# A change to a kernel

A Trainium2 kernel in Tile. Each change is traced through the code before it is run; then its result is given, and at the end why.

## The inputs

From the reference program:

~~~python
D_MODEL = 1024
BATCH = 1
SEQ = 256
DEPTH = 2
N_HEADS = 16
N_KV_HEADS = 4
HEAD_DIM = D_MODEL // N_HEADS
GROUP = N_HEADS // N_KV_HEADS
QKV_DIM = (N_HEADS + 2 * N_KV_HEADS) * HEAD_DIM
ROT_DIM = HEAD_DIM // 4
ROPE_THETA = 500000.0
MOBA_BLOCK = 256
MOBA_TOPK = 3
MOBA_QCHUNK = 16
SWA_WINDOW = 128
D_FF = 3584
N_EXPERTS = 8
TOP_K = 2
PLE_DIM = 256
LN_EPS = 1e-5
N_EVEN = (DEPTH + 1) // 2
N_ODD = DEPTH // 2
kernel_name = "moba_swa_sink_deepnorm_moe_hybrid"
_drawn_inputs = setup_inputs
def setup_inputs(seed: int = 0) -> dict:
    key = jax.random.key(seed)
    ks = jax.random.split(key, 20)
    f32 = jnp.float32
    beta = (8.0 * DEPTH) ** -0.25
    def nrm(k, shape, fan_in, scale=1.0):
        return jax.random.normal(k, shape, f32) * (scale * fan_in ** -0.5)
    x = jax.random.normal(ks[0], (BATCH, SEQ, D_MODEL), f32)
    p = jax.random.normal(ks[1], (DEPTH, BATCH, SEQ, PLE_DIM), f32)
    positions = jnp.broadcast_to(jnp.arange(SEQ, dtype=jnp.int32)[None, :], (BATCH, SEQ))
    w_qkv = nrm(ks[2], (DEPTH, D_MODEL, QKV_DIM), D_MODEL)
    w_o = nrm(ks[3], (DEPTH, N_HEADS * HEAD_DIM, D_MODEL), N_HEADS * HEAD_DIM, beta)
    ln_mix_g = 1.0 + 0.05 * jax.random.normal(ks[4], (DEPTH, D_MODEL), f32)
    ln_mix_b = 0.02 * jax.random.normal(ks[5], (DEPTH, D_MODEL), f32)
    ln_ffn_g = 1.0 + 0.05 * jax.random.normal(ks[6], (DEPTH, D_MODEL), f32)
    ln_ffn_b = 0.02 * jax.random.normal(ks[7], (DEPTH, D_MODEL), f32)
    sinks = 0.5 * jax.random.normal(ks[8], (N_ODD, N_HEADS), f32)
    w_ffn_gate = nrm(ks[9], (N_EVEN, D_MODEL, D_FF), D_MODEL)
    w_ffn_up = nrm(ks[10], (N_EVEN, D_MODEL, D_FF), D_MODEL)
    w_ffn_down = nrm(ks[11], (N_EVEN, D_FF, D_MODEL), D_FF, beta)
    w_router = nrm(ks[12], (N_ODD, D_MODEL, N_EXPERTS), D_MODEL)
    w_exp_gate = nrm(ks[13], (N_ODD, N_EXPERTS, D_MODEL, D_FF), D_MODEL)
    w_exp_up = nrm(ks[14], (N_ODD, N_EXPERTS, D_MODEL, D_FF), D_MODEL)
    w_exp_down = nrm(ks[15], (N_ODD, N_EXPERTS, D_FF, D_MODEL), D_FF, beta)
    w_ple_proj = nrm(ks[16], (DEPTH, PLE_DIM, D_MODEL), PLE_DIM, 0.5)
    w_ple_gate = nrm(ks[17], (DEPTH, D_MODEL, D_MODEL), D_MODEL)
    return {"x": x, "p": p, "positions": positions, "w_qkv": w_qkv, "w_o": w_o,
            "ln_mix_g": ln_mix_g, "ln_mix_b": ln_mix_b, "ln_ffn_g": ln_ffn_g, "ln_ffn_b": ln_ffn_b,
            "sinks": sinks, "w_ffn_gate": w_ffn_gate, "w_ffn_up": w_ffn_up, "w_ffn_down": w_ffn_down,
            "w_router": w_router, "w_exp_gate": w_exp_gate, "w_exp_up": w_exp_up, "w_exp_down": w_exp_down,
            "w_ple_proj": w_ple_proj, "w_ple_gate": w_ple_gate}
def setup_inputs(seed=0):
    import zlib
    import numpy as np
    out = dict(_drawn_inputs(seed))
    spreads = {}
    factors = {'sinks': 8.0}
    for name, (base, spread) in spreads.items():
        noise = np.random.default_rng([zlib.crc32(name.encode()), seed]).standard_normal(out[name].shape)
        drawn = base * np.exp(spread * noise) if base else spread * noise
        out[name] = __import__('jax').numpy.asarray(drawn.astype(out[name].dtype))
    for name, factor in factors.items():
        out[name] = (out[name] * factor).astype(out[name].dtype)
    return out
~~~

## The kernel

This version passes the check below. Parts that the changes do not touch are left out, as marked.

~~~python
import math
from contextlib import ExitStack, contextmanager
import numpy as np
import concourse.bass as bass
import concourse.tile as tile
from concourse import mybir
from concourse._compat import with_exitstack
from concourse.masks import make_identity
F32 = mybir.dt.float32
F32R = mybir.dt.float32r
BF16 = mybir.dt.bfloat16
I32 = mybir.dt.int32
# ... lines 13 to 17 left out
P = 128
D = 1024
S = 256
NT = S // P
KD = D // P
NH, NKV, DH = 16, 4, 64
NQ = NH * DH
NK = NKV * DH
QKV = NQ + 2 * NK
# ... lines 27 to 29 left out
DFF = 3584
NE = 8
PLE = 256
DEPTH = 2
EPS = 1e-5
ALPHA = (2.0 * DEPTH) ** 0.25
NEG = -1e30
# ... lines 37 to 67 stand in the diff
    const = ctx.enter_context(tc.tile_pool(name="const", bufs=1))
    act = ctx.enter_context(tc.tile_pool(name="act", bufs=1))
    wraw = ctx.enter_context(tc.tile_pool(name="wraw", bufs=1))
    whl = ctx.enter_context(tc.tile_pool(name="whl", bufs=1))
    ps = ctx.enter_context(tc.tile_pool(name="ps", bufs=1, space=PSUM))
    def acc_bank(name):
        return ps.tile([P, CB], F32, tag="acc", bufs=4, name=name)
    def gu_bank(name):
        return ps.tile([P, CB], F32, tag="gu", bufs=2, name=name)
    def tr_bank(name):
        return ps.tile([P, CB], F32, tag="tr", bufs=2, name=name)
# ... lines 79 to 113 stand in the diff
        pool, tag, size = ring_slot("hl")
        hi = pool.tile([P, 2048], F32R, tag=tag + "hi", bufs=size, name=f"hi_{name}")
        lo = pool.tile([P, 2048], F32R, tag=tag + "lo", bufs=size, name=f"lo_{name}")
        n = nk * cols
        pieces = [slice(i * piece, (i + 1) * piece) for i in range(n // piece)]
# ... lines 119 to 137 stand in the diff
        nc.tensor.matmul(o, xl, wh, start=False, stop=stop)
    def split_psum(hi, lo, src):
        nc.scalar.activation(hi, src, AF.Copy)
        nc.vector.tensor_tensor(lo, src, hi.bitcast(F32), op=ALU.subtract)
    @contextmanager
    def in_order(engines=("PE", "DVE", "Activation", "Pool")):
# ... lines 144 to 146 left out
        for e in engines:
            last = None
            for ins in traced[start:]:
                if ins.engine == getattr(mybir.EngineType, e):
                    if last is not None:
                        tc.add_manual_dep(ins, last.name, mybir.DependencyInfo(
# ... lines 153 to 155 left out
    for t in range(NT):
        x.append(act.tile([P, D], F32, tag=f"x{t}", name=f"x_in{t}"))
# ... lines 158 to 186 left out
    def rope_tables():
# ... lines 188 to 208 left out
        src = ang
        for n, cc in ((kh, c1), (kl, c1), (kh, c2), (kl, c2), (kk, c3)):
            nc.vector.scalar_tensor_tensor(r, n, -cc, src, op0=ALU.mult, op1=ALU.add)
            src = r
# ... lines 213 to 215 left out
        nc.vector.tensor_scalar(sinn[:, :, 0, :], sinn[:, :, 1, :], -1.0, None, op0=ALU.mult)
        nc.vector.tensor_scalar(kk, r, -1.0, None, op0=ALU.mult)
        nc.vector.tensor_tensor(kk, kk, r, op=ALU.max)
        nc.vector.tensor_scalar(kk, kk, -1.0, math.pi / 2, op0=ALU.mult, op1=ALU.add)
        nc.scalar.activation(cosd[:, :, 0, :], kk, AF.Sin)
        nc.vector.tensor_copy(cosd[:, :, 1, :], cosd[:, :, 0, :])
    def transposed(xt, t, name, bank=None):
        hi, lo = x_parts(t, name)
        for h in range(2):
            transpose_half(xt, hi, lo, h, (bank or tr_bank)(f"pt_{name}{t}{h}"))
        return hi, lo
    def x_parts(t, name):
        return [act.tile([P, KD, P], F32R, tag=f"xT{s}", bufs=2, name=f"xT{s}_{name}{t}") for s in "hl"]
    def transpose_half(xt, hi, lo, h, pt):
        for k in range(4):
            nc.tensor.transpose(pt[:, k * P:(k + 1) * P], xt[:, (4 * h + k) * P:(4 * h + k + 1) * P], ident)
# ... lines 232 to 242 stand in the diff
    def ln_stats(st, z, c):
        nc.vector.bn_stats(st[:, c, :], z[:, c * CB:(c + 1) * CB])
    def ln_scale(st, mv):
        nc.vector.bn_aggr(mv[:, 0:2], st.rearrange("p a b -> p (a b)"))
        nc.vector.tensor_scalar(mv[:, 2:3], mv[:, 1:2], EPS, None, op0=ALU.add)
        nc.gpsimd.tensor_tensor(mv[:, 3:4], mv[:, 2:3], mhalf, op=ALU.pow)
    def ln_center(z, xo, mv, lg, cs):
        nc.vector.scalar_tensor_tensor(xo[:, cs], z[:, cs], mv[:, 0:1], lg[:, cs], op0=ALU.subtract, op1=ALU.mult)
    def ln_shift(xo, mv, lb, cs):
        nc.vector.scalar_tensor_tensor(xo[:, cs], xo[:, cs], mv[:, 3:4], lb[:, cs], op0=ALU.mult, op1=ALU.add)
    halves = [slice(c * CB, (c + 1) * CB) for c in range(2)]
    def layer_norm(z, lg, lb, xo, t):
        st, mv = ln_tiles(t)
        for c in range(2):
            ln_stats(st, z, c)
        ln_scale(st, mv)
        for cs in halves:
            ln_center(z, xo, mv, lg, cs)
            ln_shift(xo, mv, lb, cs)
    def new_x(t, name):
        return act.tile([P, D], F32, tag=f"x{t}", name=f"{name}{t}")
    def ple_operands(i):
# ... lines 265 to 267 left out
        for t in range(NT):
            pt = tr_bank(f"plt{i}{t}")
# ... lines 270 to 273 left out
    def ple_proj(i, pT, unit):
        wh, wl = unit
        pj = {}
        for t in range(NT):
            for c in range(2):
                b = acc_bank(f"pj{i}{t}{c}")
                for k in range(2):
                    cs = slice(c * CB, (c + 1) * CB)
# ... lines 282 to 286 left out
    def mixer(i, x, xT, rest=None):
        odd = i % 2 == 1
        with tc.tile_pool(name=f"mix{i}", bufs=1, reuse_waits="tile") as mp:
            wq, wo = a["w_qkv"], a["w_o"]
            kT = []
            for h in range(2):
                b = xring.tile([P, 2, 2, 2, S], F32R, tag="xraw", bufs=2, name=f"kT{h}")
                kT.append((b[:, 0], b[:, 1]))
            kzb = xring.tile([P, 2048], F32, tag="xhi", bufs=1, name="kz")
# ... lines 296 to 298 left out
            qTb = xring.tile([P, NT, 2, 4, P], F32R, tag="xlo", bufs=1, name="qT")
            v = mp.tile([P, NT, NK], F32, name="v")
            for t in range(NT):
                nc.gpsimd.memset(kz[t], 0.0)
            if odd:
                sk = mp.tile([P, NH], F32, name="sk")
# ... lines 305 to 311 stand in the diff
                    wh, wl = us[k // 4]
                    mm3(b, xT[t][0][:, k, :], xT[t][1][:, k, :], wh[:, k % 4, :], wl[:, k % 4, :],
                        k == 0, k == KD - 1)
                return b
            def rope(xv, nh, t, name):
                tmp = rtmp[:, t]
                r = xv[:, :, 0:ROT].rearrange("p h (a d) -> p h a d", a=2)
                for s in range(2):
                    nc.vector.tensor_tensor(
                        tmp[:, :nh, s, :], r[:, :, 1 - s, :],
                        sinn[:, t, None, s, :].to_broadcast([P, nh, HALF]), op=ALU.mult)
                for s in range(2):
                    nc.vector.tensor_tensor(
                        r[:, :, s, :], r[:, :, s, :],
                        cosd[:, t, None, s, :].to_broadcast([P, nh, HALF]), op=ALU.mult)
                nc.vector.tensor_tensor(r, r, tmp[:, :nh], op=ALU.add)
            def keys(t, kv):
                nc.vector.tensor_copy(kz[t][:, :, DH:2 * DH], kv[:, 0:NK].rearrange("p (g d) -> p g d", g=NKV))
                nc.scalar.activation(v[:, t, :], kv[:, NK:2 * NK], AF.Copy)
                rope(kz[t][:, :, DH:2 * DH], NKV, t, "k")
            def key_parts(h):
                kTh, kTl = kT[h]
                for t in range(NT):
                    pt = tr_bank(f"kt{i}{h}{t}")
                    for gg in range(2):
                        for b in range(2):
                            c0 = DH if b == 0 else 0
                            nc.tensor.transpose(pt[:, (2 * gg + b) * P:(2 * gg + b + 1) * P],
                                                kz[t][:, 2 * h + gg, c0:c0 + P], ident)
# ... lines 341 to 349 stand in the diff
                rope(q, 8, t, "q")
                qTh, qTl = qTb[:, t, 0], qTb[:, t, 1]
                pt = tr_bank(f"qt{i}{h}{t}")
                for pr in range(4):
                    nc.tensor.transpose(pt[:, pr * P:(pr + 1) * P],
                                        q[:, 2 * pr:2 * pr + 2, :].rearrange("p h d -> p (h d)"), ident)
                split_psum(qTh, qTl, pt.rearrange("p (k t) -> p k t", k=4))
                qT[h, t] = qTh, qTl
            def scores(h, t, bank, pool):
                nkey = (t + 1) * P
                hb = CB // nkey
                qTh, qTl = qT[h, t]
                kTh, kTl = kT[h]
                sb = pool(f"s{i}{h}{t}{bank}")
                mask = m_own if t == 0 else m_two[i].rearrange("p a k -> p (a k)")
                npair = hb // 2
                for pp in range(npair):
                    pr = bank * npair + pp
                    g = pr // 2
                    o = sb[:, pp * 2 * nkey:(pp + 1) * 2 * nkey].rearrange("p (b k) -> p b k", b=2)
                    nc.tensor.matmul(o, qTh[:, pr, :], kTh[:, g, :, 0:nkey], start=pp == 0, stop=False)
                    nc.tensor.matmul(o, qTh[:, pr, :], kTl[:, g, :, 0:nkey], start=False, stop=False)
                    nc.tensor.matmul(o, qTl[:, pr, :], kTh[:, g, :, 0:nkey], start=False, stop=False)
                nc.tensor.matmul(sb, identb, mask[:, None, :].to_broadcast([P, hb, nkey]), start=False, stop=True)
                h0 = h * 8 + bank * hb
                s3 = sb.rearrange("p (h k) -> p h k", h=hb)
                sm = mp.tile([P, 3, 4], F32, tag="sm", bufs=4, name="sm")
                nm, su, rs = sm[:, 0, :hb], sm[:, 1, :hb], sm[:, 2, :hb]
                nc.vector.tensor_reduce(nm, s3, axis=AX.X, op=ALU.max, negate=True)
                if odd:
                    es = mp.tile([P, 4], F32, tag="es", bufs=4, name="es")
# ... lines 381 to 387 stand in the diff
                if odd:
                    nc.vector.tensor_tensor(su, su, es[:, :hb], op=ALU.add)
                nc.vector.reciprocal(rs, su)
                for hh in range(hb):
                    nc.vector.tensor_scalar(pm[:, hh * nkey:(hh + 1) * nkey], pm[:, hh * nkey:(hh + 1) * nkey],
                                            rs[:, hh:hh + 1], None, op0=ALU.mult)
                pt = tr_bank(f"pt{i}{h}{t}{bank}")
# ... lines 395 to 405 stand in the diff
                    for kt in range(t + 1):
                        for b in range(2):
                            hl = 2 * pr + b
                            bank, hh = hl // hb, hl % hb
                            g = (h * 8 + hl) // 4
                            nc.tensor.matmul(ob[b * DH:(b + 1) * DH, pr * P:(pr + 1) * P],
                                             v[:, kt, g * DH:(g + 1) * DH], PT[h, t, bank][:, hh * (t + 1) + kt, :],
                                             start=kt == 0, stop=kt == t)
                split_psum(aTs[t][0][:, 4 * h:4 * h + 4, :], aTs[t][1][:, 4 * h:4 * h + 4, :],
                           ob.rearrange("p (k t) -> p k t", k=4))
            def attend(h, t, pools):
                n = 2 * (t + 1)
                for bank in range(n):
                    scores(h, t, bank, pools[bank])
                values(h, t)
            warm = mp.tile([P, 1], F32, name="warm")
            nc.scalar.activation(warm, mhalf, AF.Exp)
            kvu = q_units(2)
            if rest:
                rest()
            q0u = q_units(0)
            for t in range(NT):
# ... lines 428 to 436 stand in the diff
            for t in range(NT):
                queries(0, t, qb[t])
            key_parts(1)
            pT = ple_operands(i)
            attend(0, 0, [acc_bank] * 2)
# ... lines 442 to 445 left out
            pj = ple_proj(i, pT, pp)
            attend(1, 0, [gu_bank] * 2)
            attend(1, 1, [gu_bank, gu_bank, acc_bank, acc_bank])
            xo, xT = [], []
            for t in range(NT):
                ob = [acc_bank(f"ob{i}{t}{c}") for c in range(2)]
                for h in range(2):
                    for c in range(2):
                        wh, wl = us[h, c]
                        for k in range(4):
                            mm3(ob[c], aTs[t][0][:, 4 * h + k, :], aTs[t][1][:, 4 * h + k, :],
                                wh[:, k, :], wl[:, k, :], h == 0 and k == 0, h == 1 and k == 3)
                z = residual(x, ob, t)
                xn = new_x(t, "xm")
                layer_norm(z, lg, lb, xn, t)
                xo.append(xn)
                xT.append(transposed(xn, t, f"b{i}"))
# ... lines 463 to 469 stand in the diff
            us[m] = [w_unit(src, h * 4 * P, 4, DFF, f * CB, CB, f"{m}{name}{f}{h}", piece=piece) for h in range(2)]
        order = [(m, n) for m in "gu" for n in range(len(toks))]
        if by_token:
            order.sort(key=lambda v: v[1])
        sg, hs = {}, {}
        for m, n in order:
            xh, xl = toks[n]
            b = gu_bank(f"{m}{name}{f}{n}")
            for k in range(KD):
# ... lines 479 to 488 stand in the diff
        pt = tr_bank(f"ht{name}")
        for j in range(4):
            nc.tensor.transpose(pt[:, j * P:(j + 1) * P], hv[:, j * P:(j + 1) * P], ident)
        return h_split(fp, pt, bufs)
    def h_split(fp, pt, bufs):
        hh = fp.tile([P, 4, P], F32R, tag="hTh", bufs=bufs, name="hTh")
        hl = fp.tile([P, 4, P], F32R, tag="hTl", bufs=bufs, name="hTl")
        split_psum(hh, hl, pt.rearrange("p (k t) -> p k t", k=4))
        return hh, hl
    def down_units(wd, off, f, name):
        src = dram(wd, off, [[1, 1]])
        return [w_unit(src, f * CB + h * 2 * P, 2, D, 0, D, f"d{name}{f}{h}") for h in range(2)]
    def down(ob, parts, us, f):
        for k in range(4):
            for c in range(2):
                down_step(ob, parts, us, f, k, c)
    def down_step(ob, parts, us, f, k, c, by_col=False):
        hh, hl = parts
        if by_col:
            wh, wl = (v[:, k, :] for v in us[c])
        else:
            wh, wl = (v[:, k % 2, halves[c]] for v in us[k // 2])
        mm3(ob[c], hh[:, k, :], hl[:, k, :], wh, wl, f == 0 and k == 0, f == NFC - 1 and k == 3)
    def residual(x, ob, t):
        z = act.tile([P, D], F32, tag=f"z{t}", name=f"z{t}")
        for c in range(2):
            cs = slice(c * CB, (c + 1) * CB)
            nc.vector.scalar_tensor_tensor(z[:, cs], x[t][:, cs], ALPHA, ob[c], op0=ALU.mult, op1=ALU.add)
        return z
    def dense_ffn(i, x, xT):
        j = i // 2
# ... lines 520 to 526 stand in the diff
            for f in range(NFC):
                hs = gate_up(hb, a["w_ffn_gate"], a["w_ffn_up"], off, f, xT, f"f{i}", f in (0, NFC - 1))
                if prev is not None:
# ... lines 530 to 536 stand in the diff
                down(ob[t], prev[t], us, NFC - 1)
                z = residual(x, ob[t], t)
# ... lines 539 to 545 stand in the diff
    iota8 = const.tile([P, NE], F32, name="iota8")
    nc.gpsimd.iota(iota8, pattern=[[1, NE]], base=0, channel_multiplier=0, allow_small_or_imprecise_dtypes=True)
    before = const.tile([P, P], BF16, name="before")
    nc.gpsimd.memset(before, 1.0)
    nc.gpsimd.affine_select(before, before, pattern=[[1, P]], compare_op=ALU.is_gt, fill=0.0,
# ... lines 551 to 553 left out
    def router_parts(j):
        wr = const.tile([P, KD, NE], F32, name="wr")
        nc.sync.dma_start(wr, a["w_router"][j].rearrange("(k p) e -> p k e", p=P))
        wrh = const.tile([P, KD, NE], F32R, name="wrh")
        wrl = const.tile([P, KD, NE], F32R, name="wrl")
        nc.scalar.activation(wrh, wr, AF.Copy)
        nc.vector.tensor_tensor(wrl, wr, wrh.bitcast(F32), op=ALU.subtract)
        return wrh, wrl
    def route(i, xT, rp, wrh, wrl):
# ... lines 563 to 578 left out
        for t in range(NT):
# ... lines 580 to 592 left out
            oh = rp.tile([P, 2, NE], F32, name=f"oh{t}")
# ... lines 594 to 600 left out
            gates.append(g)
            selb.append(sb)
            pp = tr_bank(f"pp{t}")
            nc.tensor.matmul(pp[:, :NE], before, sb, start=True, stop=t == 0)
            if t == 1:
                nc.tensor.matmul(pp[:, :NE], ones, selb[0], start=False, stop=True)
            p1 = rp.tile([P, NE], F32, name=f"p1{t}")
            nc.vector.scalar_tensor_tensor(p1, pp[:, :NE], 1.0, sb, op0=ALU.add, op1=ALU.mult)
            pos1.append(p1)
        pc = tr_bank("cnt")
        for t in range(NT):
            nc.tensor.matmul(pc[:, :NE], ones, selb[t], start=t == 0, stop=t == NT - 1)
        most = rp.tile([P, 1], F32, name="most")
        nc.vector.tensor_reduce(most, pc[:, :NE], axis=AX.X, op=ALU.max)
        mosti = rp.tile([P, 1], I32, name="mosti")
        nc.vector.tensor_copy(mosti, most)
        return gates, pos1, mosti
    def moe(i, x, xT, router, pj):
# ... lines 619 to 644 stand in the diff
            for t in range(NT):
# ... lines 646 to 668 stand in the diff
                for t in range(NT):
                    q = fp.tile([P, C], F32R, tag=f"pe{t}", bufs=2, name=f"pe{t}")
                    nc.vector.tensor_scalar(q, iota1, p1[t][:, e:e + 1], None, op0=ALU.is_equal)
                    pe.append(q)
                out2 = []
                for s in range(2):
                    g = act.tile([P, KD, P], F32R, tag=("xTh", "xTl")[s], bufs=2, name=f"xe{s}_{e}")
                    for h in range(2):
                        pg = tr_bank(f"pg{e}{s}{h}")
                        for k in range(4):
                            ks = slice((4 * h + k) * P, (4 * h + k + 1) * P)
                            for t in range(NT):
                                nc.tensor.matmul(pg[:, k * C:(k + 1) * C], xs[t][s][:, ks], pe[t],
                                                 start=t == 0, stop=t == NT - 1)
                        dst = g[:, 4 * h:4 * h + 4, :].rearrange("p k t -> p (k t)")
                        if s == 0:
                            nc.scalar.activation(dst, pg, AF.Copy)
                        else:
                            nc.vector.tensor_copy(dst, pg)
                    out2.append(g)
                pt = tr_bank(f"ppt{e}")
                for t in range(NT):
                    nc.tensor.transpose(pt[:, t * P:(t + 1) * P], pe[t].bitcast(F32), ident)
                peT = fp.tile([P, NT, P], F32R, tag="peT", bufs=2, name="peT")
# ... lines 693 to 702 stand in the diff
            def scatter_add(sp, e, peT, parts, c, t):
                scatter_mm(sp, peT, parts, t)
                scatter_sum(sp, e, c, t)
            def scatter_sum(sp, e, c, t):
                nc.vector.scalar_tensor_tensor(y[t][:, halves[c]], sp, gates[t][:, e:e + 1], y[t][:, halves[c]],
                                               op0=ALU.mult, op1=ALU.add)
            def scatter(fp, e, ob, peT):
                for c in range(2):
                    parts = scatter_parts(fp, ob, c)
                    for t in range(NT):
                        scatter_add(tr_bank(f"sp{e}{c}{t}"), e, peT, parts, c, t)
            def experts(fp, p1, name, first=None):
                got = {0: gather(fp, 0, p1)}
                prev = None
                pend = None
                def finish(prev):
                    pe, pf, parts, ob = prev
                    us = down_units(a["w_exp_down"], (j * NE + pe) * D * DFF, pf, f"{name}{pe}")
                    down(ob, parts, us, pf)
                    return (pe, ob) if pf == NFC - 1 else None
                for e in range(NE):
                    xh, xl = got[e][:2]
                    off = (j * NE + e) * D * DFF
                    ob = [acc_bank(f"eo{name}{e}{c}") for c in range(2)]
                    for f in range(NFC):
                        ready = first is not None and e == 0 and f == 0
# ... lines 729 to 742 stand in the diff
                if first is not None:
# ... lines 744 to 758 stand in the diff
                    for k in range(4):
                        down_step(ob, parts, us, f, k, 0, True)
                    turn["hl"] = 0
                    us.append(w_split(raws[1]))
                    pg = [w_parts(r, CB) for r in raws[2:5]]
                    o0 = oparts(ob, 0)
                    high, low = [p[1] for p in pg], [p[2] for p in pg]
                    for n in range(4):
                        high[0](n)
                    low[0](0)
                    for k in range(2):
                        down_step(ob, parts, us, f, k, 1, True)
                    scatter_add(sp[0][0], e, peT, o0, 0, 0)
                    scatter_mm(sp[1][0], peT, o0, 1)
                    low[0](1)
                    for k in range(2, 4):
                        down_step(ob, parts, us, f, k, 1, True)
                    o1 = oparts(ob, 1)
                    ln_stats(st0, y[0], 0)
# ... lines 778 to 792 stand in the diff
                        ln_shift(xo[0], mv0, lb, cs)
                    scatter_sum(sp[1][0], e, 0, 1)
                    transpose_half(xo[0], *xh[0], 0, tr_bank("c00"))
                    scatter_sum(sp[1][1], e, 1, 1)
                    transpose_half(xo[0], *xh[0], 1, tr_bank("c01"))
                    turn["hl"] = 1
                    pg.append(w_parts(raws[5], CB))
                    units = [p[0] for p in pg]
                    for n in range(4):
# ... lines 802 to 808 stand in the diff
                    b = [acc_bank(f"pl{c}") for c in range(2)]
                    gate_mm(b[0], xh[0], units[:2], range(KD))
                    s = gate_sigmoid(b[0], sig(0, 0))
                    gate_mm(b[1], xh[0], units[2:], range(5))
                    for cs in halves:
                        ln_center(y[1], xo[1], mv1, lg, cs)
                    for cs in halves:
                        ln_shift(xo[1], mv1, lb, cs)
                    for h in range(2):
                        transpose_half(xo[1], *xh[1], h, gu_bank(f"c1{h}"))
                    gate_mm(b[1], xh[0], units[2:], range(5, KD))
# ... lines 820 to 844 stand in the diff
                        q = fp.tile([P, NE], F32, name=f"pos2{t}")
# ... lines 846 to 853 stand in the diff
    def gate_mm(b, xT, units, ks):
        xh, xl = xT
        for u in range(2):
            steps = [k for k in ks if k // 4 == u]
            wh, wl = units[u]
            for k in steps:
                nc.tensor.matmul(b, xh[:, k, :], wh[:, k % 4, :], start=k == 0, stop=False)
                nc.tensor.matmul(b, xh[:, k, :], wl[:, k % 4, :], start=False, stop=False)
            for k in steps:
                nc.tensor.matmul(b, xl[:, k, :], wh[:, k % 4, :], start=False, stop=k == KD - 1)
# ... lines 864 to 866 left out
    def gate_out(x, t, cs, s, pj, emit):
        nc.vector.tensor_tensor(s, s, pj, op=ALU.mult)
        nc.vector.tensor_tensor(x[t][:, cs], s, x[t][:, cs], op=ALU.add)
        if emit:
            nc.sync.dma_start(out[0, t * P:(t + 1) * P, cs], x[t][:, cs])
    def ple_token(x, t, xT, pj, us, sig, emit):
        for c in range(2):
            s = sig(t, c)
            parts = 2 if emit and (t, c) == (NT - 1, 1) else 1
            n = CB // parts
            for m in range(parts):
                b = acc_bank(f"pg{t}{c}{m}")[:, :n]
                cs = slice(m * n, (m + 1) * n)
# ... lines 880 to 887 left out
    for i in range(DEPTH):
# ... lines 889 to 894 left out
        else:
            x = dense_ffn(i, x, xT)
            us = [w_unit(*b) for b in ple_gate_blocks(i)]
            xT = [transposed(x[t], t, f"c{i}") for t in range(NT)]
            for t in range(NT):
                ple_token(x, t, xT[t], pj, us, lambda t, c: act.tile([P, CB], F32, tag=f"z{t}", name="sig"), False)
# ... lines 901 to 918 left out
~~~

## The check

Each version is built for the chip and then run in the instruction-level simulator with its race detector on. The run must end, and the outputs must be finite and agree with the reference within bounds. A version can fail by a data race, a semaphore race, a deadlock, NaN or inf, wrong values, a read of memory that it has not written, or a refusal by the build. The simulator fills memory that was never written with NaN and refuses most reads of bytes that still belong to an earlier tile. Tile gives a tile its slot at its first write; tiles of one tag take their slots in the order in which the code first writes them, while other ready work may be reordered; a deadlock over slots is found when the kernel is built.

## Change 1, to the kernel above

~~~diff
--- before.py
+++ after.py
@@ -37,31 +37,10 @@
 CB = 512
 NFC = DFF // CB
 C = 128
-RAW, HL = 3, 4
-PIECE = 1024
-Q_PIECE = 512
-WO_PIECE = 1024
-PM = 2
-MOWN = False
-FFN3 = True
-HTB = 2
-KEEP = False
-POOL = False
-OWN_FIRST = False
-LAZY = True
-XLO = "v"
-FP = 512
-SGC = True
-NB = 1
-PRE = "vvv"
-POST = "gvgv"
-LP = 512
-LP2 = 512
-TF = True
-def ENG(nc, e):
-    return {"v": nc.vector, "g": nc.gpsimd}[e]
-ACT_PT = True
-FP2 = 1024
+XHL = False
+Z = True
+L = True
+DLX = False
 @with_exitstack
 def trunk(ctx: ExitStack, tc: tile.TileContext, a: dict, out: bass.AP):
     nc = tc.nc
@@ -79,35 +58,30 @@
     def dram(t, offset, ap):
         return bass.AP(tensor=t.tensor, offset=t.offset + offset, ap=ap)
     xring = ctx.enter_context(tc.tile_pool(name="xring", bufs=1))
-    standing = (wraw, "raw", RAW, whl, "", HL)
-    second = (xring, "xraw", 2, xring, "x", 1)
-    rings = [standing]
-    turn = {"raw": 0, "hl": 0}
+    standing = [(wraw, "raw", 3)], [(whl, "", 4)]
+    second = [(xring, "xraw", 2)], [(xring, "x", 1)]
+    rings = {}
+    turn = {}
+    def use_rings(raw, hl):
+        rings["raw"], rings["hl"] = raw, hl
+        turn["raw"] = turn["hl"] = 0
     def ring_slot(kind):
-        n = turn[kind]
+        k = turn[kind] % sum(z[2] for z in rings[kind])
         turn[kind] += 1
-        sizes = [r[:3] if kind == "raw" else r[3:] for r in rings]
-        if kind == "hl" and OWN_FIRST:
-            sizes.reverse()
-        k = n % sum(z[2] for z in sizes)
-        for z in sizes:
+        for z in rings[kind]:
             if k < z[2]:
                 return z
             k -= z[2]
-    def use_rings(*r):
-        rings[:] = r
-        turn["raw"] = turn["hl"] = 0
-    def keep(ins):
-        return tc.keep_in_program_order(ins) if KEEP else ins
+    use_rings(*standing)
     def w_load(src, row0, nk, width, col0, cols, name, parts=1):
         pool, tag, size = ring_slot("raw")
         raw = pool.tile([P, 2048], F32, tag=tag, bufs=size, name=f"raw_{name}")
         m = nk // parts
         for i in range(parts):
-            keep(nc.sync.dma_start(
+            nc.sync.dma_start(
                 raw[:, i * m * cols:(i + 1) * m * cols].rearrange("p (k c) -> p k c", c=cols),
                 dram(src, (row0 + i * m * P) * width + col0, [[width, P], [P * width, m], [1, cols]]),
-            ))
+            )
         return raw, nk, cols, name
     def w_parts(loaded, piece):
         raw, nk, cols, name = loaded
@@ -119,19 +93,19 @@
         def high(i):
             cs = pieces[i]
             nc.scalar.activation(hi[:, cs], raw[:, cs], AF.Copy)
-        def low(i, on=nc.vector):
+        def low(i):
             cs = pieces[i]
-            on.tensor_tensor(lo[:, cs], raw[:, cs], hi[:, cs].bitcast(F32), op=ALU.subtract)
+            nc.vector.tensor_tensor(lo[:, cs], raw[:, cs], hi[:, cs].bitcast(F32), op=ALU.subtract)
         return (hi[:, :n].rearrange("p (k c) -> p k c", c=cols),
                 lo[:, :n].rearrange("p (k c) -> p k c", c=cols)), high, low
-    def w_split(loaded, piece=PIECE, on=None):
+    def w_split(loaded, piece=1024):
         unit, high, low = w_parts(loaded, piece)
         for i in range(loaded[1] * loaded[2] // piece):
             high(i)
-            low(i, on or nc.vector)
+            low(i)
         return unit
-    def w_unit(*args, parts=1, piece=PIECE, on=None):
-        return w_split(w_load(*args, parts=parts), piece, on)
+    def w_unit(*args, piece=1024):
+        return w_split(w_load(*args), piece)
     def mm3(o, xh, xl, wh, wl, start, stop):
         nc.tensor.matmul(o, xh, wh, start=start, stop=False)
         nc.tensor.matmul(o, xh, wl, start=False, stop=False)
@@ -232,11 +206,10 @@
         v = pt.rearrange("p (k t) -> p k t", k=4)
         split_psum(hi[:, 4 * h:4 * h + 4, :], lo[:, 4 * h:4 * h + 4, :], v)
     def ln_params(g, b, i):
-        lg = act.tile([P, D], F32, tag="lng", name="lng")
-        lb = act.tile([P, D], F32, tag="lnb", name="lnb")
-        nc.sync.dma_start(lg, dram(g, i * D, [[0, P], [1, D]]))
-        nc.sync.dma_start(lb, dram(b, i * D, [[0, P], [1, D]]))
-        return lg, lb
+        ln = act.tile([P, 2, D], F32, tag="ln", name="ln")
+        for m, v in enumerate((g, b)):
+            nc.sync.dma_start(ln[:, m], dram(v, i * D, [[0, P], [1, D]]))
+        return ln[:, 0], ln[:, 1]
     def ln_tiles(t):
         return (act.tile([P, 2, nc.vector.BN_STATS_DIM], F32, tag=f"st{t}", name="st"),
                 act.tile([P, 4], F32, tag=f"mv{t}", name="mv"))
@@ -305,7 +278,7 @@
                 nc.sync.dma_start(sk, dram(a["sinks"], (i // 2) * NH, [[0, P], [1, NH]]))
             def q_units(j):
                 src = dram(wq, i * D * QKV, [[1, 1]])
-                return [w_unit(src, h * 4 * P, 4, QKV, j * CB, CB, f"qkv{i}{j}{h}", piece=Q_PIECE) for h in range(2)]
+                return [w_unit(src, h * 4 * P, 4, QKV, j * CB, CB, f"qkv{i}{j}{h}", piece=512) for h in range(2)]
             def project(j, us, t):
                 b = gu_bank(f"qkv{i}{j}{t}")
                 for k in range(KD):
@@ -341,9 +314,6 @@
                     split_psum(kTh[:, :, :, t * P:(t + 1) * P], kTl[:, :, :, t * P:(t + 1) * P],
                                pt.rearrange("p (g b t) -> p g b t", g=2, b=2))
             aTs, qT, PT = {}, {}, {}
-            if not LAZY:
-                for t in range(NT):
-                    aTs[t] = [mp.tile([P, KD, P], F32R, name=f"aT{s}{t}") for s in "hl"]
             def queries(h, t, bank):
                 q = mp.tile([P, 8, DH], F32, tag="q", bufs=2, name="q")
                 nc.scalar.activation(q.rearrange("p h d -> p (h d)"), bank, AF.Copy, scale=DH ** -0.5)
@@ -381,7 +351,7 @@
                     nc.vector.scalar_tensor_tensor(nm, sk[:, h0:h0 + hb], -1.0, nm, op0=ALU.mult, op1=ALU.min)
                     nc.vector.tensor_tensor(es[:, :hb], sk[:, h0:h0 + hb], nm, op=ALU.add)
                     nc.scalar.activation(es[:, :hb], es[:, :hb], AF.Exp)
-                pm = mp.tile([P, CB], F32, tag="pm", bufs=PM, name="pm")
+                pm = mp.tile([P, CB], F32, tag="pm", bufs=2, name="pm")
                 for hh in range(hb):
                     nc.scalar.activation(pm[:, hh * nkey:(hh + 1) * nkey], s3[:, hh, :], AF.Exp,
                                          bias=nm[:, hh:hh + 1], accum_out=su[:, hh:hh + 1])
@@ -395,11 +365,11 @@
                 for b in range(4):
                     nc.tensor.transpose(pt[:, b * P:(b + 1) * P], pm[:, b * P:(b + 1) * P], ident)
                 w = mp.tile([P, 4, P], F32, tag="pT", bufs=4, name="pT")
-                (nc.scalar.copy if bank % 2 or ACT_PT else nc.vector.tensor_copy)(w.rearrange("p b t -> p (b t)"), pt)
+                nc.scalar.copy(w.rearrange("p b t -> p (b t)"), pt)
                 PT[h, t, bank] = w
             def values(h, t):
                 hb = CB // ((t + 1) * P)
-                if LAZY and h == 0:
+                if h == 0:
                     aTs[t] = [mp.tile([P, KD, P], F32R, name=f"aT{s}{t}") for s in "hl"]
                 ob = tr_bank(f"o{i}{h}{t}")
                 for pr in range(4):
@@ -428,9 +398,9 @@
                 keys(t, project(2, kvu, t))
             qb = [project(0, q0u, t) for t in range(NT)]
             q1u = q_units(1)
-            pp = w_unit(dram(a["w_ple_proj"], i * PLE * D, [[1, 1]]), 0, 2, D, 0, D, f"pp{i}", piece=WO_PIECE)
+            pp = w_unit(dram(a["w_ple_proj"], i * PLE * D, [[1, 1]]), 0, 2, D, 0, D, f"pp{i}")
             src = dram(wo, i * D * D, [[1, 1]])
-            us = {(h, c): w_unit(src, h * 4 * P, 4, D, c * CB, CB, f"wo{i}{h}{c}", piece=WO_PIECE)
+            us = {(h, c): w_unit(src, h * 4 * P, 4, D, c * CB, CB, f"wo{i}{h}{c}")
                   for h in range(2) for c in range(2)}
             lg, lb = ln_params(a["ln_mix_g"], a["ln_mix_b"], i)
             key_parts(0)
@@ -463,7 +433,7 @@
         return xo, xT, pj
     def buffers(fp):
         return {k: [fp.tile([P, CB], F32, name=f"{k}{n}") for n in range(2)] for k in ("sg", "h")}
-    def gate_up(hb, wg, wu, off, f, toks, name, by_token=False, piece=PIECE):
+    def gate_up(hb, wg, wu, off, f, toks, name, by_token=False, piece=1024):
         us = {}
         for m, w in (("g", wg), ("u", wu)):
             src = dram(w, off, [[1, 1]])
@@ -479,10 +449,10 @@
                 wh, wl = us[m][k // 4]
                 mm3(b, xh[:, k, :], xl[:, k, :], wh[:, k % 4, :], wl[:, k % 4, :], k == 0, k == KD - 1)
             if m == "g":
-                sg[n] = hb["sg"][(f + n) % 2]
+                sg[n] = hb["sg"][(f + n) % len(hb["sg"])]
                 nc.scalar.activation(sg[n], b, AF.Silu)
             else:
-                hs[n] = hb["h"][(f + n) % 2]
+                hs[n] = hb["h"][(f + n) % len(hb["h"])]
                 nc.vector.tensor_tensor(hs[n], b, sg[n], op=ALU.mult)
         return hs
     def h_parts(fp, hv, name, bufs=2):
@@ -520,7 +490,7 @@
         off = j * D * DFF
         lg, lb = ln_params(a["ln_ffn_g"], a["ln_ffn_b"], i)
         with tc.tile_pool(name=f"ffn{i}", bufs=1, reuse_waits="tile") as fp:
-            use_rings(standing, second, *([(fp, "yraw", 0, fp, "y", 1)] if FFN3 else []))
+            use_rings(standing[0] + second[0], standing[1] + second[1] + [(fp, "y", 1)])
             hb = buffers(fp)
             ob = [[acc_bank(f"fo{i}{t}{c}") for c in range(2)] for t in range(NT)]
             prev = None
@@ -530,7 +500,7 @@
                     us = down_units(a["w_ffn_down"], off, f - 1, f"f{i}")
                     for t in range(NT):
                         down(ob[t], prev[t], us, f - 1)
-                prev = [h_parts(fp, hs[t], f"{i}{f}{t}", HTB) for t in range(NT)]
+                prev = [h_parts(fp, hs[t], f"{i}{f}{t}") for t in range(NT)]
             us = down_units(a["w_ffn_down"], off, NFC - 1, f"f{i}")
             xo = []
             for t in range(NT):
@@ -539,7 +509,7 @@
                 xn = new_x(t, "xf")
                 layer_norm(z, lg, lb, xn, t)
                 xo.append(xn)
-            use_rings(standing)
+            use_rings(*standing)
         return xo
     iota1 = const.tile([P, C], F32, name="iota1")
     nc.gpsimd.iota(iota1, pattern=[[1, C]], base=1, channel_multiplier=0, allow_small_or_imprecise_dtypes=True)
@@ -619,26 +589,20 @@
         j = i // 2
         y = [act.tile([P, D], F32, tag=f"z{t}", name=f"y{t}") for t in range(NT)]
         with tc.tile_pool(name=f"route{i}", bufs=1, reuse_waits="tile") as rp:
-            use_rings(standing, second)
-            if MOWN:
-                turn["hl"] = HL
-            if MOWN:
-                turn["hl"] = HL
+            use_rings(standing[0] + second[0] + ([(rp, "zraw", 1)] if Z else []) + ([(act, "ln", 1)] if L else [])
+                      + ([] if XHL else [(xring, "xhi", 1), (xring, "xlo", 1)]), standing[1] + (second[1] if XHL else []))
             off = j * NE * D * DFF
             first = {m: [w_load(dram(w, off, [[1, 1]]), h * 4 * P, 4, DFF, 0, CB, f"{m}e00{h}") for h in range(2)]
                      for m, w in (("g", a["w_exp_gate"]), ("u", a["w_exp_up"]))}
-            us0 = [w_split(v, FP) for v in first["g"]]
-            first_u = [w_split(v, FP) for v in first["u"]]
+            us0 = [w_split(v, 512) for v in first["g"]]
+            first_u = [w_split(v, 512) for v in first["u"]]
             def first_gate(t):
                 b = gu_bank(f"ge00{t}")
                 gate_mm(b, xT[t], us0, range(KD))
                 return b
             def h_buffers():
-                got = {}
-                for t, n in enumerate(("sg", "h")):
-                    b = act.tile([P, 2, CB], F32, tag=f"x{t}", name=n)
-                    got[n] = [b[:, 0, :], b[:, 1, :]]
-                return got
+                b = act.tile([P, 2, CB], F32, tag="x0", name="sgh")
+                return {"sg": [b[:, 0]], "h": [b[:, 1]]}
             gb = [first_gate(0)]
             gates, pos1, most = route(i, xT, rp, *router)
             xs = []
@@ -646,23 +610,24 @@
                 hi = rp.tile([P, D], F32R, name=f"xhi{t}")
                 lo = rp.tile([P, D], F32R, name=f"xlo{t}")
                 nc.scalar.activation(hi, x[t], AF.Copy)
-                (nc.vector if XLO == "v" else nc.gpsimd).tensor_tensor(lo, x[t], hi.bitcast(F32), op=ALU.subtract)
+                nc.vector.tensor_tensor(lo, x[t], hi.bitcast(F32), op=ALU.subtract)
                 xs.append((hi, lo))
             gb.append(first_gate(1))
             for t in range(NT):
                 nc.scalar.mul(y[t], x[t], ALPHA)
             hb = h_buffers()
+            sg0 = act.tile([P, NT, CB], F32, tag="x1", name="sg0")
             for t in range(NT):
-                nc.scalar.activation(hb["sg"][t], gb[t], AF.Silu)
+                nc.scalar.activation(sg0[:, t], gb[t], AF.Silu)
             def first_chunk(e0):
                 xh, xl, _, pe = e0
                 g = acc_bank("sgg")
                 for t in range(NT):
-                    nc.tensor.matmul(g, pe[t].bitcast(F32), hb["sg"][t], start=t == 0, stop=t == NT - 1)
-                nc.scalar.activation(hb["h"][1], g, AF.Copy)
+                    nc.tensor.matmul(g, pe[t].bitcast(F32), sg0[:, t], start=t == 0, stop=t == NT - 1)
+                nc.scalar.activation(hb["sg"][0], g, AF.Copy)
                 b = gu_bank("ue00")
                 gate_mm(b, (xh, xl), first_u, range(KD))
-                nc.vector.tensor_tensor(hb["h"][0], b, hb["h"][1], op=ALU.mult)
+                nc.vector.tensor_tensor(hb["h"][0], b, hb["sg"][0], op=ALU.mult)
                 return [hb["h"][0]]
             def gather(fp, e, p1):
                 pe = []
@@ -693,10 +658,9 @@
                 nc.scalar.activation(peT.rearrange("p a b -> p (a b)"), pt[:, :NT * P], AF.Copy)
                 return out2[0], out2[1], peT, pe
             def scatter_parts(fp, ob, c):
-                oh = fp.tile([P, CB], F32R, tag="oh", bufs=1, name="oh")
-                ol = fp.tile([P, CB], F32R, tag="ol", bufs=1, name="ol")
-                split_psum(oh, ol, ob[c])
-                return oh, ol
+                o = act.tile([P, 2, CB], F32R, tag="x1", name="o")
+                split_psum(o[:, 0], o[:, 1], ob[c])
+                return o[:, 0], o[:, 1]
             def scatter_mm(sp, peT, parts, t):
                 for n, o in enumerate(parts):
                     nc.tensor.matmul(sp, peT[:, t, :], o, start=n == 0, stop=n == 1)
@@ -729,14 +693,13 @@
                         if ready:
                             hs = first(got[0])
                         else:
-                            hs = gate_up(hb, a["w_exp_gate"], a["w_exp_up"], off, f, [(xh, xl)], f"{name}{e}",
-                                         piece=FP2 if first is not None and e == 0 and f == 1 else PIECE)
+                            hs = gate_up(hb, a["w_exp_gate"], a["w_exp_up"], off, f, [(xh, xl)], f"{name}{e}")
                         if pend is not None:
                             scatter(fp, pend[0], pend[1], got[pend[0]][2])
                             pend = None
                         if prev is not None:
                             pend = finish(prev)
-                        parts = h_parts(fp, hs[0], f"{name}{e}{f}")
+                        parts = h_parts(fp, hs[0], f"{name}{e}{f}", 1)
                         prev = (e, f, parts, ob)
                         if f == 3 and e + 1 < NE:
                             got[e + 1] = gather(fp, e + 1, p1)
@@ -744,15 +707,20 @@
                     return prev[2], prev[3], got[NE - 1][2]
                 pend = finish(prev)
                 scatter(fp, pend[0], pend[1], got[pend[0]][2])
-            def ending(parts, ob, peT, oparts, xo, sig):
+            def ending(parts, ob, peT, oparts, sig):
                 e, f = NE - 1, NFC - 1
                 src = dram(a["w_exp_down"], (j * NE + e) * D * DFF, [[1, 1]])
                 blocks = [(src, f * CB, 4, D, c * CB, CB, f"dl{c}") for c in range(2)]
-                raws = [w_load(*b, parts=n) for b, n in zip(blocks + ple_gate_blocks(i), (1, 2, 1, 1, 1, 1))]
+                turn["raw"] = 0
+                raws = [w_load(*b, parts=n) for b, n in zip(blocks, (1, 2))]
+                lg, lb = ln_params(a["ln_ffn_g"], a["ln_ffn_b"], i)
+                pgb = ple_gate_blocks(i)
+                raws += [w_load(*b) for b in pgb[:3]]
+                turn["raw"] = 0
+                raws.append(w_load(*pgb[3]))
                 (st0, mv0), (st1, mv1) = (ln_tiles(t) for t in range(NT))
                 xh = [x_parts(t, f"c{i}") for t in range(NT)]
                 sp = [[tr_bank(f"sl0{c}") for c in range(2)], [gu_bank(f"sl1{c}") for c in range(2)]]
-                pool = nc.gpsimd if POOL else nc.vector
                 with in_order():
                     turn["hl"] = 1
                     us = [w_split(raws[0])]
@@ -778,15 +746,16 @@
                     scatter_add(sp[0][1], e, peT, o1, 1, 0)
                     scatter_mm(sp[1][1], peT, o1, 1)
                     ln_stats(st0, y[0], 1)
-                    low[0](2, pool)
-                    low[0](3, pool)
+                    low[0](2)
+                    low[0](3)
                     for m in (1, 2):
                         for n in range(4):
                             high[m](n)
-                    low[1](0, pool)
+                    low[1](0)
                     ln_scale(st0, mv0)
                     for n in range(1, 4):
-                        low[1](n, pool)
+                        low[1](n)
+                    xo = [new_x(t, "xf") for t in range(NT)]
                     for cs in halves:
                         ln_center(y[0], xo[0], mv0, lg, cs)
                     for cs in halves:
@@ -802,7 +771,7 @@
                         pg[3][1](n)
                     for n in range(4):
                         low[2](n)
-                        pg[3][2](n, pool)
+                        pg[3][2](n)
                     for c in range(2):
                         ln_stats(st1, y[1], c)
                     ln_scale(st1, mv1)
@@ -820,25 +789,20 @@
                     gate_out(xo, 0, halves[0], s, pj[0, 0], True)
                     gate_out(xo, 0, halves[1], gate_sigmoid(b[1], sig(0, 1)), pj[0, 1], True)
                     ple_token(xo, 1, xh[1], pj, units, sig, True)
-                return units
-            def finish(us, sig):
-                xo = []
+                return units, lg, lb
+            def finish(us, lg, lb, sig):
+                xo = [new_x(t, "xf") for t in range(NT)]
                 for t in range(NT):
-                    xn = new_x(t, "xf")
-                    layer_norm(y[t], lg, lb, xn, t)
-                    xo.append(xn)
+                    layer_norm(y[t], lg, lb, xo[t], t)
                 for t in range(NT):
                     ple_token(xo, t, transposed(xo[t], t, f"c{i}"), pj, us, sig, True)
-            lg, lb = ln_params(a["ln_ffn_g"], a["ln_ffn_b"], i)
             with tc.tile_pool(name=f"moe{i}", bufs=1, reuse_waits="tile") as fp:
                 def sig(t, c):
-                    return fp.tile([P, CB], F32, tag=("oh", "ol")[c], bufs=1, name="sig")
+                    return fp.tile([P, CB], F32, tag=("hTh", "hTl")[c], bufs=1, name="sig")
                 parts, ob, peT = experts(fp, pos1, "e", first_chunk)
-                xo = [new_x(t, "xf") for t in range(NT)]
-                us = ending(parts, ob, peT, lambda *v: scatter_parts(fp, *v), xo, sig)
+                us = ending(parts, ob, peT, lambda *v: scatter_parts(fp, *v), sig)
                 with tc.If(nc.values_load(most[0:1, 0:1], min_val=0, max_val=S) > C):
-                    use_rings(second)
-                    turn["raw"] = turn["hl"] = 0
+                    use_rings(*second)
                     hb = h_buffers()
                     pos2 = []
                     for t in range(NT):
@@ -846,8 +810,8 @@
                         nc.vector.tensor_scalar(q, pos1[t], float(C), None, op0=ALU.subtract)
                         pos2.append(q)
                     experts(fp, pos2, "m")
-                    finish(us, sig)
-            use_rings(standing)
+                    finish(*us, sig)
+            use_rings(*standing)
     def ple_gate_blocks(i):
         src = dram(a["w_ple_gate"], i * D * D, [[1, 1]])
         return [(src, h * 4 * P, 4, D, c * CB, CB, f"pg{i}{c}{h}") for c in range(2) for h in range(2)]
~~~

### Trace

1. Hunks, in order.
- Constants: tuning names and `ENG` go; `XHL, Z, L, DLX` arrive.
- Rings: `standing` and `second` become pairs of lists; `use_rings(raw, hl)` sets both kinds; `keep`, `on` and `w_unit`'s `parts` go.
- `ln_params`: one `act` tile, tag "ln", [P, 2, D], instead of two.
- Mixer: literals replace constants.
- `gate_up`: index modulo `len(...)`.
- Dense FFN: the raw ring loses "yraw"; the hl ring keeps "y".
- MoE start: the raw ring gains "zraw" (rp), "ln" (act), "xhi" and "xlo" (xring); the hl ring is whl only.
- `h_buffers`: one tile in "x0"; `sg0` in "x1"; `first_chunk` follows.
- `scatter_parts`: one "x1" tile. `h_parts` gets bufs 1 in experts.
- `ending`: loads reordered, `ln_params` and `new_x` moved inside, all low splits on Vector. `sig` moves to "hTh"/"hTl". `finish` takes `lg, lb`.

2. Ring selection. `standing[0] + second[0] + ...` joins lists of triples, and `k = turn % sum(z[2])` walks them. MoE raw sum: 3+2+1+1+1+1 = 9. Turns 0, 1, 2 give "raw", 3, 4 "xraw", 5 "zraw", 6 "ln", 7 "xhi", 8 "xlo", 9 "raw" again. For hl, the tag "" gives "hi"/"lo" with size 4, or "x" gives "xhi"/"xlo". Each size matches the tag's bufs. Every raw tile is 2048 F32 = 8192 bytes. "ln" is 2*1024*4 = 8192, and `kz` and `qT` are 8192 as well, so no tag grows.

3. Removed names. Printed uses of `PIECE`, `Q_PIECE`, `WO_PIECE`, `PM`, `HTB`, `FP`, `FP2`, `XLO`, `POOL` and `pool` in `ending` are all replaced. `low[m](n)` now takes one argument at each printed call. Lines 889 to 894 and 901 to 918 are left out, so nothing is concluded from them.

4. Space in MoE. Added: zraw, 8192 bytes in rp. Removed from fp: oh 2048, ol 2048, one hTh 2048, one hTl 2048, together 8192. In act, lng+lnb 8192 becomes ln 8192. "x0" and "x1" stay at 4096. The net is zero while both rp and fp are open. The FFN pool keeps its size, since "yraw" had size 0. Space closes.

5. Does the "ln" slot lose parameters still needed? The layer 1 mixer reads `lg, lb` in `layer_norm` before moe starts, and the first "ln" raw tile is turn 6, well after. Its writer waits for that release. During experts nobody reads norm parameters. `ending` then allocates ln after `raws[0:2]`, and the last raw tile there was already split by an earlier `gate_up` or `down_units`. Inside the If the raw ring is `second[0]`, xraw alone, so `lg, lb` survive to `finish(*us, sig)`. The returned triple `units, lg, lb` matches `finish(us, lg, lb, sig)`.

6. Loads in `ending`. Turn 0: dl0 raw, dl1 raw. After ln: turn 2 pg0 raw, turns 3 and 4 pg1, pg2 xraw. Reset: pg3 raw. Tag "raw" has three slots, so pg3 takes dl0's. Can that lock? dl0 is read only by `us = [w_split(raws[0])]`, first in the ordered block, while pg3's split comes much later. The sync queue waits on pg3 with only the output stores behind it in `ending`. No cycle.

7. hl slots in `ending`. us0, us1, pg0, pg1 fill four; pg2 takes us0's after `down_step(..., k, 0, True)`, and pg3 takes us1's after the c=1 steps. The writes `high[m](n)` for m=2 and for `pg[3]` stand after those matmuls in the ordered block. The four gate units stay in whl through the If, whose hl ring is xring.

8. hl ring of 4 in experts. At the start us0 and first_u take all four; the next split is in `gate_up` at f=1, after `first_chunk` has consumed `first_u`. At a middle chunk, e=3 f=2: g0, g1, u0, u1 take four, each freed by matmuls ahead of the next two from `finish(prev)`. At the last, e=7 f=6, `gate_up` follows the same way and `ending` begins with prev outstanding. In the If the ring is one unit: g0 is read for k 0..3 before g1 for k 4..7, and slots are given at first write, so it moves.

9. "x0" and "x1". `x[t]` is read by the hi/lo split and by `nc.scalar.mul(y[t], x[t], ALPHA)`; `sg0` is first written afterwards, and "x0" first in `first_chunk` by `nc.scalar.activation(hb["sg"][0], g, AF.Copy)`. That write precedes the multiply that reads it. Both operands of `nc.tensor.matmul(g, ...)` are F32: `pe[t].bitcast(F32)` and `sg0[:, t]`. Both halves of `sg0` are filled.
At f=1 the indices are 1 % 1 = 0 and n is only 0. Is `h[0]` overwritten before its transpose? `h_parts(fp, hs[0], ...)` is traced before the next `gate_up`, so the write is a tracked WAR wait.

10. Scatter in "x1". The first scatter is at e=1 f=1, after `sg0`'s last reader. c=0's two `scatter_add` calls precede c=1's `scatter_parts`. In `ending`: o0 is read by `scatter_add(sp[0][0]...)` and `scatter_mm(sp[1][0]...)`; o1's writer waits for these PE instructions, which sit ahead of the k=2,3 steps. o1 is read by its add and mm; then `xo[1]` is first written by `ln_center(y[1], xo[1], ...)`. No reader of o1 follows it. `xo[0]` takes "x0" after `h_parts` read the last chunk. Does in_order make a loop? Each wait points to an instruction earlier in program order, apart from the wait of pg3's load for `w_split(raws[0])`, which stands first in the ordered block, so no.
The operands `o[:, 0]`, `o[:, 1]` are F32R, written by Scalar Copy and Vector subtract from PSUM; one PSUM input, legal.

11. hTh/hTl with one buffer. `finish(prev)` reads the old parts, and `h_parts` writes the new after it. The parts given to `ending` are read up to the c=1, k=3 step; `sig(0, 0)` is written after `gate_mm(b[0], ...)`. hTh as [P,4,P] and sig as [P,CB] are both 2048 bytes. `sig(1, 0)` waits for `gate_out` of token 0, already traced.

12. The If: `hb = h_buffers()` rebinds the closure that experts reads; "x0" waits for token 0's stores. `scatter_parts` uses "x1" after xo[1]'s stores. `finish` allocates xo[0] and xo[1] after the last h_parts and scatter. y still holds the sums, since `ln_center` writes only xo. Where `first` is None, `sg0` is not used.

13. FFN ring: raw 5, hl 6. For f=0 by token, four units are live; 6 suffices, and raw tiles are freed at their split. `len(hb["sg"])` is 2 there, as before. `use_rings(*standing)` restores before fp closes.

14. The low splits on Vector keep the same arithmetic. Each low needs its high, issued earlier on Scalar; `low[0](2)` follows `high[0]` for n 0..3. Tile draws the cross-engine wait.

15. Weighing: the riskiest access is the "x1" tile serving sg0, then o0, o1 and xo[1] in one slot. It is closed by the order of `scatter_mm(sp[1][1], peT, o1, 1)` before `ln_center(y[1], xo[1], ...)`. The next is "ln" as a raw slot, closed by `use_rings(*second)` in the If. Space nets to zero. The remaining doubt lies in the lines left out. The forecast is a pass.

Verdict before the run: it passes the check (chance of passing: 84 in 100).

### Result

The version passed the check.

## Why change 1 passed

A near version deadlocked:

~~~text
DeadlockException: Deadlock detected!
Tile sg_4098 (needed by I-4100, InstActivation from kernel.py::622) is waiting for a slot of tag 'x0' of pool 'act' (bufs=1); all of that tag's slots are held by xm0_3763.
Tile raw_ue021_4354 (needed by I-4355, InstDMACopy from kernel.py::81) is waiting for a slot of tag 'xraw' of pool 'xring' (bufs=2); all of that tag's slots are held by raw_de000_4281, raw_de001_4289.
Tile hi_de001_4291 (needed by I-4293, InstActivation from kernel.py::95) is waiting for a slot of tag 'xhi' of pool 'xring' (bufs=1); all of that tag's slots are held by hi_ge010_4199.
[cut]
~~~

From that version to this one (the hunks that bear on the fault; 9 others are left out):

~~~diff
--- before.py
+++ after.py
@@ -588,5 +588,5 @@
     def moe(i, x, xT, router, pj):
         j = i // 2
-        y = x
+        y = [act.tile([P, D], F32, tag=f"z{t}", name=f"y{t}") for t in range(NT)]
         with tc.tile_pool(name=f"route{i}", bufs=1, reuse_waits="tile") as rp:
             use_rings(standing[0] + second[0] + ([(rp, "zraw", 1)] if Z else []) + ([(act, "ln", 1)] if L else [])
@@ -602,14 +602,12 @@
                 return b
             def h_buffers():
-                got = {}
-                for t, n in enumerate(("sg", "h")):
-                    b = act.tile([P, 2, CB], F32, tag=f"x{t}", name=n)
-                    got[n] = [b[:, 0, :], b[:, 1, :]]
-                return got
+                b = act.tile([P, 2, CB], F32, tag="x0", name="sgh")
+                return {"sg": [b[:, 0]], "h": [b[:, 1]]}
             gb = [first_gate(0)]
             gates, pos1, most = route(i, xT, rp, *router)
             xs = []
             for t in range(NT):
-                hi, lo = ((rp if t == 0 else act).tile([P, D], F32R, tag=f"z{n}", name=f"x{n}{t}") for n in range(2))
+                hi = rp.tile([P, D], F32R, name=f"xhi{t}")
+                lo = rp.tile([P, D], F32R, name=f"xlo{t}")
                 nc.scalar.activation(hi, x[t], AF.Copy)
                 nc.vector.tensor_tensor(lo, x[t], hi.bitcast(F32), op=ALU.subtract)
@@ -617,17 +615,18 @@
             gb.append(first_gate(1))
             for t in range(NT):
-                nc.scalar.mul(x[t], x[t], ALPHA)
+                nc.scalar.mul(y[t], x[t], ALPHA)
             hb = h_buffers()
+            sg0 = act.tile([P, NT, CB], F32, tag="x1", name="sg0")
             for t in range(NT):
-                nc.scalar.activation(hb["sg"][t], gb[t], AF.Silu)
+                nc.scalar.activation(sg0[:, t], gb[t], AF.Silu)
             def first_chunk(e0):
                 xh, xl, _, pe = e0
                 g = acc_bank("sgg")
                 for t in range(NT):
-                    nc.tensor.matmul(g, pe[t].bitcast(F32), hb["sg"][t], start=t == 0, stop=t == NT - 1)
-                nc.scalar.activation(hb["h"][1], g, AF.Copy)
+                    nc.tensor.matmul(g, pe[t].bitcast(F32), sg0[:, t], start=t == 0, stop=t == NT - 1)
+                nc.scalar.activation(hb["sg"][0], g, AF.Copy)
                 b = gu_bank("ue00")
                 gate_mm(b, (xh, xl), first_u, range(KD))
-                nc.vector.tensor_tensor(hb["h"][0], b, hb["h"][1], op=ALU.mult)
+                nc.vector.tensor_tensor(hb["h"][0], b, hb["sg"][0], op=ALU.mult)
                 return [hb["h"][0]]
             def gather(fp, e, p1):
~~~

The easiest break is the handover of "x0" and "x1". `h_buffers` takes "x0" while the layer's input still occupies it, and `sg0` takes "x1". This is safe because `y` has its own tiles, `tag=f"z{t}"`. The last printed readers of `x[t]` are the hi/lo split and `nc.scalar.mul(y[t], x[t], ALPHA)`. Both are traced before the first writes of `sg0` and of the "x0" buffer, so both slots can be released.

The near version had `y = x` and `nc.scalar.mul(x[t], x[t], ALPHA)`, yet `h_buffers` still asked for "x0" and "x1". There `xm0` stays live until `scatter_sum` and the final layer norm. Those depend on expert results, which start from the `sg` tile that wants the same single slot. The message names this pair: `sg_4098` waits for 'x0', held by `xm0_3763`. The waits on 'xraw' and 'xhi' in the message are likely consequences, since their holders need work behind the missing `sg`.

The rule comes from the task's slot rule and the message: a first write waits until the slot's holder is released, and a cycle is found at build. The later tenants of "x1" (`o`, then `xo[1]`) each follow the previous tenant's last reader in program order.

On a chip. No chip run of this version is shown, and a pass in the simulator leaves that open.

The trace in hindsight. Step 9 decided it: it puts the last reads of `x[t]`, the mul into `y` included, before the first writes of "x0" and "x1". Step 10 carries "x1" on through `o` and `xo[1]`. Step 15 ranks the later "x1" handovers highest; the near run broke earlier, at "x0". The pass settles, for this build and simulator, that the tiles fit, as step 4 forecast, and that the ring order of steps 6 to 8 does not deadlock; it does not measure the net growth of step 4. Step 3 left the unprinted lines open; the build shows that they refer to no missing name on the paths it traced. Whether the simulated run entered the If is not shown, so steps 8 and 12 are confirmed there only as built.

To carry over. When scratch buffers take over the slot of a layer's input, check that the running sum does not live in that input tile, and that the input's last reader is traced before the scratch's first write.
